# A change to a kernel

A Trainium2 kernel in raw Bass. Each change is traced through the code before it is run; then its result is given, and at the end why.

## The inputs

From the reference program:

~~~python
D_MODEL = 2048
BATCH = 1
SEQ = 256
DEPTH = 1
D_MIX = D_MODEL
HEAD_DIM = 128
ATT_HEADS = (D_MIX // 2) // HEAD_DIM
D_ATT = ATT_HEADS * HEAD_DIM
D_RNN = D_MIX - D_ATT
RNN_BLOCKS = 8
RNN_BLOCK = D_RNN // RNN_BLOCKS
CONV_WIDTH = 4
LRU_C = 8.0
Q_BLOCK = 128
COL_Q = 0
COL_K = COL_Q + D_ATT
COL_V = COL_K + D_ATT
COL_F = COL_V + D_ATT
COL_RX = COL_F + ATT_HEADS
COL_RG = COL_RX + D_RNN
D_IN_PROJ = COL_RG + D_RNN
N_GROUPS = 4
EXPERTS_PER_GROUP = 8
N_EXPERTS = N_GROUPS * EXPERTS_PER_GROUP
TOP_K_INNER = 2
D_EXPERT = D_MODEL // 8
D_PLE = 256
FORGET_BIAS_INIT = 2.0
EPS = 1e-6
N_HEADS_DIFF = 6
N_HEADS_MOBA = 4
N_HEADS_DIL = 6
N_SELF_HEADS = N_HEADS_DIFF + N_HEADS_MOBA + N_HEADS_DIL
W_DIFF = N_HEADS_DIFF * HEAD_DIM
W_MOBA = N_HEADS_MOBA * HEAD_DIM
W_DIL = N_HEADS_DIL * HEAD_DIM
MIX_WIDTH = W_DIFF + W_MOBA + W_DIL
DIFF_QK_DIM = HEAD_DIM // 2
MOBA_BLOCK = 256
MOBA_TOPK = 3
MOBA_Q_CHUNK = 64
DIL_PAIRS = ((128, 1), (512, 4), (2048, 16))
N_MEM = 256
def setup_inputs(seed=0):
    out = dict(first_inputs(seed))
    for name, value in second_inputs(seed + 1).items():
        if name != "x":
            out[name + "_2"] = value
    return out
def setup_inputs(seed=0):
    import zlib
    import numpy as np
    out = dict(_drawn_inputs(seed))
    spreads = {}
    factors = {'mix_norm': 3.053,
     'q_norm': 5.334,
     'k_norm': 5.74,
     'b_rec_gate': 8.0,
     'b_in_gate': 8.0,
     'ple_norm': 8.0,
     'g_mix_2': 3.879,
     'diff_lambda_2': 5.557,
     'diff_subln_2': 6.719,
     'g_cross_2': 8.0,
     'g_mem_2': 8.0,
     'g_ffn_2': 4.649,
     'conv_b_2': 31.081,
     'g_final_2': 7.756}
    for name, (base, spread) in spreads.items():
        noise = np.random.default_rng([zlib.crc32(name.encode()), seed]).standard_normal(out[name].shape)
        drawn = base * np.exp(spread * noise) if base else spread * noise
        out[name] = __import__('jax').numpy.asarray(drawn.astype(out[name].dtype))
    for name, factor in factors.items():
        out[name] = (out[name] * factor).astype(out[name].dtype)
    return out
~~~

## The kernel

This version passes the check below. Parts that the changes do not touch are left out, as marked.

~~~python
import math
from contextlib import ExitStack
import numpy as np
import concourse.bass as bass
from concourse import mybir
F32 = mybir.dt.float32
F32R = mybir.dt.float32r
BF16 = mybir.dt.bfloat16
I32 = mybir.dt.int32
ALU = mybir.AluOpType
ACT = mybir.ActivationFunctionType
AX_X = mybir.AxisListType.X
P = 128
S = 256
TT = S // P
D = 2048
KT = D // P
# ... lines 18 to 20 left out
N_EXPERTS = N_GROUPS * PER_GROUP
D_EXPERT = 256
D_PLE = 256
N_DIFF, N_MOBA, N_DIL = 6, 4, 6
N_SELF = N_DIFF + N_MOBA + N_DIL
N_MEM_HEADS = 4
D_FF = 5632
FF_T = D_FF // P
# ... lines 29 to 37 left out
PAIRS = N_EXPERTS // 2
# ... lines 39 to 41 left out
MAX_OVER = 7
OV_PAIR = PAIRS - 5
# ... lines 44 to 48 left out
STEPS = 6
N_STEPS = STEPS * PAIRS
GROUP = (4, 12, 0, 8)
EARLY, LATE, BEHIND = 4, 5, 6
PLACE = [EARLY, 2, 3, 0, 1, EARLY, BEHIND, LATE, 2, 3, 0, 1]
# ... lines 54 to 59 stand in the diff
BLOCKS2 = ((QK, 6, 768, 768), (QK, 8, 1024, 1024), (VAL, 0, 1536, 1792), (QK, 4, 512, 512), (QK, 10, 1280, 1280), (VAL, 4, 2048, 5376),
           (QK, 12, 2304, 2304), (QK, 16, 2816, 2816), (QK, 14, 2560, 2560), (QK, 18, 3072, 3072), (VAL, 8, 3328, 3584),
           (QK, 20, 3840, 3840), (QK, 26, 4608, 4608), (QK, 22, 4096, 4096), (QK, 28, 4864, 4864), (QK, 24, 4352, 4352),
           (QK, 30, 5120, 5120), (VAL, 12, 5632, 5888))
END2 = tuple(sum(8 if b[0] == VAL else 4 for b in BLOCKS2[:i + 1]) for i in range(len(BLOCKS2)))
# ... lines 65 to 70 stand in the diff
TURN3 = (3, 4, 5, 6)
SCORES2 = {0: 0, 2: 1, 4: 4, 6: 7, 8: 9, 10: 12, 12: 14, 14: 16}
VALUES2 = {0: 2, 4: 5, 6: 10, 12: 17}
NORM2 = 8
V_GAIN = 0
# ... lines 76 to 80 left out
N_VEC = V_CONV2 + 4 * FF_T
DIFF_SCALE = 64 ** -0.5
HEAD_SCALE = 128 ** -0.5
# ... lines 84 to 91 left out
    def at(self, k=0, div=1, mul=1):
        v = (self.n + k) // div * mul
        if self.i is None:
            return v
        assert self.per % div == 0
        turn = self.per // div * mul
        return self.i * turn + (v - self.start * turn)
def program(nc, I, out):
    ctx = ExitStack()
    with ctx:
        def sb(name, shape, dt=F32):
            return ctx.enter_context(nc.sbuf_tensor(name, shape, dt))
        def sem(name):
            return ctx.enter_context(nc.semaphore(name))
# ... lines 106 to 109 left out
        eps = sb("eps", [P, 1])
# ... lines 111 to 113 left out
        ss = sb("ss", [P, TT])
        ss_parts = sb("ss_parts", [P, 2, TT])
        rms = sb("rms", [P, TT])
        rstd2 = sb("rstd2", [P, 2, TT])
# ... lines 118 to 125 left out
        def at(name, kb, shape, dt=F32):
            off = int(kb * 1024)
            assert off + (2 if dt == BF16 else 4) * int(np.prod(shape[1:])) <= size, (name, off, shape, size)
            return nc.alloc_sbuf_tensor_at(name, shape, dt, offset=base + off)
# ... lines 130 to 133 left out
        ring_w = [mw[:, g:g + 4, :] for g in GROUP]
        xhl = at("xhl", 64, [P, 2, KT, S], F32R)
        xh, xl = xhl[:, 0, :, :], xhl[:, 1, :, :]
# ... lines 137 to 142 stand in the diff
        junk_la = at("junk_la", 63, [P, 512])
        junk_lv = at("junk_lv", 47, [P, 512])
        junk_rv = at("junk_rv", 41, [P, 1536])
# ... lines 146 to 237 left out
        hid_t = at("hid_t", 16, [P, 2, P])
# ... lines 239 to 250 left out
        bias = at("bias", 48, [P, N_SELF, S])
# ... lines 252 to 271 left out
        FA = FF_T - 2
# ... lines 273 to 277 left out
        gfin = at("gfin", 2 * FA, [P, D])
        acc = [ctx.enter_context(nc.psum_tensor(f"acc{b}", [P, 1024], F32)) for b in range(2)]
# ... lines 280 to 288 left out
        chunk_used = sem("chunk_used")
# ... lines 290 to 295 left out
        n_ss0, n_ss1, n_rms = sem("n_ss0"), sem("n_ss1"), sem("n_rms")
        n_inv, n_diag, n_early = sem("n_inv"), sem("n_diag"), sem("n_early")
        fin_scaled = sem("fin_scaled")
# ... lines 299 to 322 left out
        w_in_g = [sem(f"w_in_g{r}") for r in range(len(GROUP) + 3)]
        w_used = sem("w_used")
# ... lines 325 to 330 left out
        b_mm, b_f, b_out, b_rows, b_in = (sem(n) for n in ("b_mm", "b_f", "b_out", "b_rows", "b_in"))
        mem_in, km_ready, vm_ready, qc_ready = sem("mem_in"), sem("km_ready"), sem("vm_ready"), sem("qc_ready")
        cv_ready, sil2, af_ready, a_hi, a_lo = (sem(n) for n in ("cv_ready", "sil2", "af_ready", "a_hi", "a_lo"))
# ... lines 334 to 339 stand in the diff
        def rows4(w):
            return w.rearrange("(ko p) n -> p ko n", p=P)
        @block.sync
        def _(sp):
            n = Count()
            def load(pieces):
                r = n.n % RING
                if n.n >= RING:
                    sp.wait_ge(chunk_used, n.at(1 - RING))
                for dst, src in pieces(r):
                    sp.dma_start(dst, src).then_inc(raw_in[r], 16)
# ... lines 351 to 353 left out
            def k2(w, kt, cols):
                return lambda r: [(two_tiles(r)[:, j:j + 1, :], w[:, one(kt, j), cols]) for j in range(2)]
            def two(wa, ca, wb, cb, kt):
                k = slice(kt, kt + 2) if isinstance(kt, int) else bass.ds(kt, 2)
                return lambda r: [(two_tiles(r)[:, :, 0:256], wa[:, k, ca]), (two_tiles(r)[:, :, 256:512], wb[:, k, cb])]
            def k4(w, kt, cols):
                def pieces(r):
                    four = raw[:, r, :].rearrange("p (k n) -> p k n", k=4)
                    return [(four[:, 2 * j:2 * j + 2, :], w[:, kt + 2 * j:kt + 2 * j + 2, cols]) for j in range(2)]
                return pieces
            def one(kt, j):
                return slice(kt + j, kt + j + 1) if isinstance(kt, int) else bass.ds(kt + j, 1)
            w_in = rows4(I["w_in"][0])
            for c in range(RING):
                if c < 4:
                    for t in range(TT):
                        sp.dma_start(h[:, t, c * 512:(c + 1) * 512],
                                     I["x"][0, t * P:(t + 1) * P, c * 512:(c + 1) * 512]).then_inc(x_in[c], 16)
                load(k2(w_in, 2 * c, slice(COL_RX, COL_RX + 512)))
            def in_blocks(c0, first, end):
                with sp.Fori(first, end) as j:
# ... lines 375 to 386 left out
            with sp.Fori(0, 4) as j:
# ... lines 388 to 392 left out
            wu = I["w_expert_up"][0].rearrange("e (p k) n -> p e (k n)", p=P)
            wd = I["w_expert_down"][0].rearrange("e (ko p) n -> p (e ko) n", p=P)
            wgp = I["w_expert_gate"][0].rearrange("e (p k) n -> e p (k n)", p=P)
# ... lines 396 to 407 stand in the diff
                    sp.wait_ge(chunk_used, ND_MOE if r in (0, 1) else ND_MOE - 4)
                m = 4 // len(sources)
                for j, (w, e, c) in enumerate(sources):
                    if j not in parts:
                        continue
                    if step == FIRST_LATE:
                        sp.wait_ge(t_done, 8 * j + 8)
                    dst = ring_w[r][:, m * j:m * j + m, :].rearrange("p a b -> p (a b)")
                    sp.dma_start(dst, w[e, :, m * c * CHUNK:m * (c + 1) * CHUNK]).then_inc(w_in_g[r], 16)
            def overflow():
                sp.wait_ge(ov_list, 1)
                count = sp.value_load(over_i[0:1, 0:1], min_val=0, max_val=MAX_OVER)
                with sp.If(count > 0):
                    with sp.Fori(0, count) as i:
                        ex = sp.value_load(over_i[0:1, bass.ds(i + 1, 1)], min_val=0, max_val=N_EXPERTS - 1)
                        for j in range(4):
                            sp.wait_ge(ov_pe, i * OV_PE + (OV_X + j))
                            w_e = (wg, wu)[j // 2][:, bass.ds(ex, 1), :].rearrange("p e (k n) -> p (e k) n", k=KT)
                            sp.dma_start(ov_w[:, :, :], w_e[:, :, j % 2 * P:j % 2 * P + P]).then_inc(ov_in, 16)
                        for j in range(2):
                            sp.wait_ge(ov_pe, i * OV_PE + (OV_X + 4 + 5 * j))
                            sp.dma_start(ov_w.rearrange("p a b -> p (a b)").rearrange("p (k n) -> p k n", k=2),
# ... lines 430 to 435 stand in the diff
                load_matrix(step)
            load_matrix(6)
            load_matrix(FIRST_LATE, (0,))
            load_matrix(5)
            load_matrix(FIRST_LATE, (1,))
            for step in range(FIRST_LATE + 1, N_STEPS - 2):
                if step == STEPS * OV_PAIR + 5:
                    overflow()
                load_matrix(step)
# ... lines 445 to 451 stand in the diff
            load_columns(0)
            load_columns(1)
            def after_moe(c):
                if c < RING:
                    r = 0 if (ND_MOE + c) % RING >= 4 else 2
                    sp.wait_ge(w_used, max(q for q in range(N_STEPS) if PLACE[q] == r) + 1)
# ... lines 458 to 461 left out
            with sp.Fori(1, 4) as j:
# ... lines 463 to 469 left out
            for kind, _, ca, cb in BLOCKS2:
# ... lines 471 to 495 left out
            with sp.Fori(1, FF_T // 2) as j:
# ... lines 497 to 499 left out
                n.leave(FF_T // 2 - 1)
            w_dn = rows4(I["w_down_2"][0])
            for j in range(4):
# ... lines 503 to 516 stand in the diff
        def _(pool):
            pool.dma_start(ident[:, :], I["ident"]).then_inc(ident_in, 16)
            pool.dma_start(vec[:, :], I["vec"]).then_inc(vec_in, 16)
            pool.wait_ge(n_tp, 3)
# ... lines 521 to 553 left out
            pool.wait_ge(w_used, N_STEPS - 1)
# ... lines 555 to 561 left out
            pool.dma_start(bias[:, :, :], diagonals).then_inc(b_in, 16)
# ... lines 563 to 565 left out
            pool.wait_ge(af_ready, FF_T // 2)
            pool.wait_ge(a_lo, FF_T // 2)
            pool.wait_ge(a_hi, FF_T // 2)
            pool.dma_start(gfin[:, :], I["g_final_2"].rearrange("(a n) -> a n", a=1).broadcast_to((P, D))).then_inc(gf_in, 16)
        V_TILE = [0, 1, 2, 3, 4, 5] + [8, 9, 10, 11] + [6, 7, 12, 13, 14, 15]
        comps2 = [2] * N_DIFF + [1] * (N_MOBA + N_DIL)
        M2 = sum(comps2)
# ... lines 573 to 585 left out
        AT = [dict(units=HEADS1, comps=[1] * HEADS1, causal=True, m0=0, u0=0, t=t1, held=2, **beside_blocks),
              dict(units=N_SELF, comps=comps2, causal=True, m0=M1, u0=HEADS1, t=t2, held=2, **beside_blocks),
              dict(units=N_MEM_HEADS, comps=[1] * N_MEM_HEADS, causal=False, m0=M1 + M2, u0=HEADS1 + N_SELF, t=t3, held=4,
                   score=[acc[1 - V_BANK][:, 0:512], acc[1 - V_BANK][:, 512:1024], ps[0], ps[1]], probs=tp, outs=ps)]
# ... lines 590 to 594 left out
            return [(0, S, 0), (S, 2 * S, 0)]
        def prob_tiles(A):
            if A["causal"]:
# ... lines 598 to 604 stand in the diff
            return ps[0][:, 256:512] if g else acc[1][:, 0:256]
        def rows_of(part, t, kt):
            return x_lo[:, t, kt, :] if part else x_hi[:, kt // 8, t, kt % 8, :]
        USES = KT + 8 * (PAIRS - 1) + PAIRS + 1
        last_sum = [tp[0][:, :], tp[1][:, :], ps[0][:, :], ps[1][:, :], acc[1][:, 0:512], acc[1][:, 512:1024], ps[0][:, :], ps[1][:, :]]
# ... lines 610 to 617 left out
        def _(pe):
# ... lines 619 to 621 left out
            def three(o, wh, wl, ah_, al_, first, last, weights_stationary):
                pairs = ((wh, ah_), (wh, al_), (wl, ah_))
                if not weights_stationary:
                    pairs = ((wh, ah_), (wl, ah_), (wh, al_))
                for j, (w, a) in enumerate(pairs):
                    lhsT, rhs = (w, a) if weights_stationary else (a, w)
                    mm = pe.matmul(o, lhsT, rhs, start=first and j == 0, stop=last and j == 2, skip_group_check=True)
                return mm
            def take():
                b = bl.n % 2
                if bl.i is not None or bl.n >= 2:
                    pe.wait_ge(acc_free[b], bl.at(0, 2))
                bl.n += 1
                return acc[b]
            def chunk(k=2):
                pe.wait_ge(lo_ready, n.at(1))
                s = n.n % RING
                n.n += 1
                return tuple(w[:, s, :].rearrange("p (k n) -> p k n", k=k) for w in (whi, wlo))
# ... lines 641 to 648 left out
            def feature_chunk(o, ahl, c):
                wh, wl = chunk(4)
# ... lines 651 to 653 left out
                mm.then_inc(chunk_used, 1)
# ... lines 655 to 661 left out
            def wide_features(ahl, before, first=0):
# ... lines 663 to 675 left out
                for c, w in ahead:
                    half(w, c, 1).then_inc(chunk_used, 1)
                for c in range(first, KT // 2 - 2):
# ... lines 679 to 681 left out
                    half(w, c, 1).then_inc(chunk_used, 1)
# ... lines 683 to 689 left out
                for c, w in last:
                    half(w, c, 1).then_inc(chunk_used, 1)
            def token_chunk(o, operand, c, chunks=KT // 2):
                wh, wl = chunk()
                for k in range(2):
                    xh_, xl_ = operand(2 * c + k)
                    for t in range(TT):
                        q = slice(t * P, t * P + P)
                        mm = three(o[:, t * 512:(t + 1) * 512], wh[:, k, :], wl[:, k, :], xh_[:, q], xl_[:, q],
                                   c == 0 and k == 0, c == chunks - 1 and k == 1, False)
                mm.then_inc(chunk_used, 1)
# ... lines 701 to 756 left out
            def scored(a, s, operands, scores_extra=None):
                A = AT[a]
# ... lines 759 to 772 left out
            def turned(a, u):
                A = AT[a]
# ... lines 775 to 782 left out
            def valued(a, u, v):
                A = AT[a]
# ... lines 785 to 945 left out
            def gather(kt):
                if kt % 4 == 0:
                    pe.wait_ge(xl_ready, TT * (kt // 4 + 1))
                o = use()
                for m in range(2 * TT):
                    mm = pe.matmul(o[:, :], rows_of(m // TT, m % TT, kt), g_pack[:, m % TT, :], start=m == 0,
# ... lines 952 to 970 left out
            def weights():
                o = use()
                for g in range(PAIRS):
                    for m in range(3 * TT):
# ... lines 975 to 983 stand in the diff
                    pe.wait_ge(x_copied, 4 + 2 * g)
                if g == 0 and c in (0, 1):
                    pe.wait_ge(x_copied, 2 * c + 2)
# ... lines 987 to 999 stand in the diff
                pe.wait_ge(y_ready, 2 * (PAIRS - 1) + (k // 2 + 1 if k < 5 else 4))
                if k == 0:
                    after_uses(pe, USES)
# ... lines 1003 to 1006 left out
                pe.matmul(last_sum[k], GT[:, (PAIRS - 1) % 2, q], yh[:, cs], start=True, stop=False, skip_group_check=True)
                pe.matmul(last_sum[k], GT[:, (PAIRS - 1) % 2, q], yl[:, cs], start=False, stop=True,
                          skip_group_check=True).then_inc(last_done, 1)
            def overflow():
                pe.wait_ge(ov_list, 1)
                count = pe.value_load(over_i[0:1, 0:1], min_val=0, max_val=MAX_OVER)
                with pe.If(count > 0):
# ... lines 1014 to 1022 left out
                    with pe.Fori(0, count) as i:
# ... lines 1024 to 1041 left out
                        for k in range(8):
# ... lines 1043 to 1046 left out
                            for m in range(2):
                                mm = pe.matmul(acc[0][:, k % 2 * 512:k % 2 * 512 + 512],
                                               hid_o[:, m * S + k % 2 * P:m * S + k % 2 * P + P],
                                               w2[:, m * 1024 + k // 2 % 2 * 512:m * 1024 + k // 2 % 2 * 512 + 512], start=m == 0, stop=m == 1,
                                               skip_group_check=True)
                            mm.then_inc(ov_pe, 1)
# ... lines 1053 to 1070 stand in the diff
                g = PAIRS - 1
                pe.wait_ge(hid_lo, g + 1)
                pe.wait_ge(y_ready, 2 * g)
                for c in range(2):
                    step = STEPS * g + 4 + c
                    w = ring_w[PLACE[step]]
                    pe.wait_ge(w_in_g[PLACE[step]], w_landed(step))
                    for b in range(2):
                        n5 = slice(b * 512, b * 512 + 512)
                        for j in range(2):
                            for e in range(2):
                                r = slice(64 * e, 64 * e + 64)
                                mm = pe.matmul(acc[c][r, n5], hid_t[:, j, r], w[:, 2 * e + j, n5], start=j == 0, stop=j == 1,
                                               skip_group_check=True)
                        mm.then_inc(w_used if b else y_half, 1)
# ... lines 1086 to 1222 left out
            for u in range(N_MEM_HEADS):
                valued(2, u, lambda kt: vm[:, kt, u * P:u * P + P])
# ... lines 1225 to 1227 left out
            def parts(c):
# ... lines 1229 to 1234 left out
            tokens(heads3, 2, parts)
            tokens(heads3, 2, parts)
# ... lines 1237 to 1239 left out
            with pe.Fori(1, FF_T // 4) as j:
                n.enter(j, 16, 1)
                bl.enter(j, 4, 1)
                for _ in range(2):
                    features(xhl)
                n.leave(FF_T // 4 - 1)
                bl.leave(FF_T // 4 - 1)
            def ff(k):
                if k < FA:
# ... lines 1249 to 1256 stand in the diff
            n = Count()
            n.end = ND_MOE
            bl = Count()
            steps = Count()
            norms, rows = Count(), Count()
            def split(k):
# ... lines 1263 to 1266 left out
                if n.i is not None or m >= RING:
                    act.wait_ge(chunk_used, n.at(k + 1 - RING))
                act.activation(whi[:, m % RING, :], raw[:, m % RING, :], ACT.Copy).then_inc(hi_ready, 1)
            def consume(k):
                for _ in range(k):
# ... lines 1272 to 1276 left out
            def h_done():
                act.wait_ge(acc_free[0], (bl.n + 1) // 2)
                act.wait_ge(acc_free[1], bl.n // 2)
            def norm_rows(src, junk):
                k = rows.n
                rows.n += 1
                act.activation(junk, src[:, 0, :], ACT.Square, accum_out=ss[:, 0:1]).then_inc(n_ss0, 1)
                act.wait_ge(n_ss1, k + 1)
                act.wait_ge(n_ss0, k + 1)
                act.activation(rms[:, :], ss[:, :], ACT.Sqrt, bias=eps[:, 0:1], scale=1.0 / D).then_inc(n_rms, 1)
            def early_rows(junk):
                act.activation(junk, h[:, 0, 0:1536], ACT.Square, accum_out=ss_parts[:, 0, 0:1]).then_inc(n_early, 1)
            def late_rows(junk):
                k = rows.n
                rows.n += 1
                act.activation(junk, h[:, 0, 1536:D], ACT.Square, accum_out=ss_parts[:, 1, 0:1]).then_inc(n_ss0, 1)
                act.wait_ge(n_ss1, k + 1)
                act.activation(rms[:, :], ss[:, :], ACT.Sqrt, bias=eps[:, 0:1], scale=1.0 / D).then_inc(n_rms, 1)
            def norm_part(hi, g):
                k = norms.n
                act.wait_ge(n_tp, 8 * k + g + 1)
                for j in range(2):
                    kt = 2 * g + j
                    o = act.activation(hi[:, kt, :], tp[g % 2][:, j * S:(j + 1) * S], ACT.Copy,
                                       scale=col(V_GAIN + k * KT + kt))
# ... lines 1302 to 1315 left out
            def exps(a, s):
                A = AT[a]
                sneg, e, _ = A["t"]
                for c in range(A["comps"][s]):
                    m = A["m0"] + sum(A["comps"][:s]) + c
                    act.wait_ge(s_max, m + 1)
                    if c == 0 and s >= A["held"]:
                        act.wait_ge(pt_mm, A["u0"] + s - A["held"] + 1)
                    dst = e[:, s % A["held"], :] if c == 0 else sneg[:, m % 2, :]
                    for t, (c0, c1, _) in enumerate(spans(A)):
                        o = act.activation(dst[:, c0:c1], sneg[:, m % 2, c0:c1], ACT.Exp,
                                           bias=stat[:, m % 2, t:t + 1], scale=-1.0,
                                           accum_out=stat[:, m % 2, 2 + t:3 + t])
                    o.then_inc(s_exp, 1)
            def copied(a, u):
                A = AT[a]
# ... lines 1332 to 1334 left out
                if u >= A["held"]:
                    act.wait_ge(o_mm, A["u0"] + u - A["held"] + 1)
                act.activation(pt[:, u % A["held"], 0:w], bank(A, "probs", u)[:, 0:w], ACT.Copy).then_inc(pt_copy, 1)
# ... lines 1338 to 1369 left out
            act.activation(lru_t[:, 1, :], lru_t[:, 0, :], ACT.Exp, scale=-1.0).then_inc(lam_e, 1)
# ... lines 1371 to 1373 left out
            act.activation(f_hi[:, :], f_raw[:, :], ACT.Copy).then_inc(f_z, 1)
# ... lines 1375 to 1377 left out
            for t in range(RNN_T):
                act.wait_ge(gate_mm, t + 1)
                act.activation(r_t[:, t, :], ps[t % 2][:, 0:S], ACT.Sigmoid, bias=col(V_BREC + t))
                act.activation(i_t[:, t, :], ps[t % 2][:, S:2 * S], ACT.Sigmoid, bias=col(V_BIN + t)).then_inc(gate_read, 1)
# ... lines 1382 to 1386 left out
            def root(b):
                two_t = slice(2 * b, 2 * b + 2)
                act.wait_ge(lru_q, b + 1)
                act.activation(r_t[:, two_t, :], r_t[:, two_t, :], ACT.Sqrt).then_inc(lru_root, 1)
            def squares(b):
# ... lines 1392 to 1394 left out
                act.activation(sq1[:, 4 * b:4 * b + 4, :], qk1[:, 4 * b:4 * b + 4, :], ACT.Square).then_inc(sq_ready, 1)
# ... lines 1396 to 1416 left out
            act.activation(z_y[:, :], z_n[:, :], ACT.Exp, scale=-1.0).then_inc(f_y, 1)
            act.wait_ge(ms_mm, 1)
            act.activation(inv[:, :], ps[0][:, :], ACT.Sqrt, bias=eps[:, 0:1]).then_inc(ms_root, 1)
            consume(2)
            act.wait_ge(inv_ready, 1)
            act.activation(inv_h[:, :], inv[:, :], ACT.Copy).then_inc(inv_hi, 1)
            consume(10)
            bl.n += 2
            def out1(u):
                act.wait_ge(o_mm, u + 1)
                act.activation(o1[:, 0, u, :], bank(AT[0], "outs", u)[:, 0:S], ACT.Copy).then_inc(o_hi, 1)
# ... lines 1428 to 1438 left out
            act.activation(rnn_h[:, 0:6, :], gel[:, 0:6, :], ACT.Copy).then_inc(rnn_hi, 1)
            gelu(slice(6, 8), 1)
            act.wait_ge(rnn_ready, 2)
            act.activation(rnn_h[:, 6:8, :], gel[:, 6:8, :], ACT.Copy).then_inc(rnn_hi, 1)
# ... lines 1443 to 1445 left out
            act.activation(rt_hi[:, :], rt_raw[:, :], ACT.Copy).then_inc(rt_e, 1)
# ... lines 1447 to 1449 left out
            act.activation(pT_h[:, :, :], pT[:, :, :], ACT.Copy).then_inc(rt_e, 1)
            act.wait_ge(wpu_in, 64)
            for b in range(2):
                act.activation(wpu_hi[:, b, :, :], wpu[:, b, :, :], ACT.Copy).then_inc(wpu_split, 1)
# ... lines 1454 to 1467 left out
            act.activation(lgT[:, :], ps[0][:, 0:S], ACT.Copy).then_inc(rt_copy, 1)
            def embedded(b):
                act.wait_ge(emb_mm, b + 1)
                act.activation(upb[:, b, :, :], acc[bl.n % 2][:, :].rearrange("p (t n) -> p t n", t=TT),
                               ACT.Copy).then_inc(acc_free[bl.n % 2], 1)
                bl.n += 1
            act.wait_ge(n_inv, rows.n)
            for half in range(2):
                ks = slice(8 * half, 8 * half + 8)
                for t in range(TT):
                    act.activation(x_hi[:, half, t, :, :], h[:, t, :].rearrange("p (q k) -> p k q", k=KT)[:, ks, :], ACT.Copy,
                                   scale=rstd2[:, 1, t:t + 1]).then_inc(xh_ready, 1)
# ... lines 1480 to 1487 left out
            def gathered(kt):
                act.wait_ge(t_done, tu.n + 1)
                b = tu.n % 3
                act.activation(xp[:, kt, :], slots_tp[b][:, :], ACT.Copy, scale=gain_q[:, kt:kt + 1]).then_inc(t_read[b], 1)
                tu.n += 1
            def evict(g):
                act.wait_ge(w_ready, 1)
                act.wait_ge(w_used, STEPS * (g + 1))
                for b in range(2):
                    act.activation(yh[:, b * 1024:(b + 1) * 1024], acc[b][:, :], ACT.Copy,
                                   scale=w_slot[:, g:g + 1]).then_inc(y_hi, 1)
            def transposed(g):
                b = tu.n % 3
                act.wait_ge(t_done, tu.n + 1)
                act.activation(hid_t[:, :, :].rearrange("p a b -> p (a b)"), slots_tp[b][:, 0:S], ACT.Copy).then_inc(hid_lo, 1)
                act.activation(GT[:, g % 2, :], slots_tp[b][:, S:2 * S], ACT.Copy).then_inc(t_read[b], 1)
# ... lines 1504 to 1506 left out
            def copies(dst, first, ks):
                for e in range(2):
                    act.activation(dst[:, :, e * SLOTS:(e + 1) * SLOTS], xp[:, ks, bass.ds(first[e], SLOTS)],
                                   ACT.Copy).then_inc(x_copied, 1)
# ... lines 1511 to 1521 left out
            def overflow():
                act.wait_ge(ov_list, 1)
                count = act.value_load(over_i[0:1, 0:1], min_val=0, max_val=MAX_OVER)
                with act.If(count > 0):
                    after_uses(act, BEFORE_OV)
                    for k in range(2):
                        act.wait_ge(ov_pe, 1)
                        act.activation(ov_gt[:, 2 * k:2 * k + 2, :].rearrange("p a b -> p (a b)"), tp[k][:, :], ACT.Copy,
                                       scale=0.5).then_inc(ov_act, 1)
# ... lines 1531 to 1536 left out
            for g in range(PAIRS):
# ... lines 1538 to 1541 left out
                if g + 1 < PAIRS:
                    if g >= 2:
                        act.wait_ge(w_used, STEPS * (g - 1) + 4)
# ... lines 1545 to 1547 left out
                act.wait_ge(w_used, STEPS * g + 4)
# ... lines 1549 to 1556 left out
            def evict_last(k):
                if k % 2 == 0:
                    act.wait_ge(y_half, k // 2 + 1)
                else:
                    act.wait_ge(w_used, STEPS * PAIRS - 1 + k // 2)
                act.activation(yh[:, k * 512:(k + 1) * 512], acc[k // 2][:, k % 2 * 512:k % 2 * 512 + 512], ACT.Copy,
                                   scale=w_slot[:, PAIRS - 1:PAIRS]).then_inc(y_hi, 1)
            n.end = N_CHUNKS
            act.wait_ge(w_used, max(q for q in range(N_STEPS) if PLACE[q] == 3) + 1)
# ... lines 1566 to 1579 left out
            for b in range(4):
                if b == 0:
# ... lines 1582 to 1585 left out
                    act.wait_ge(n_inv, rows.n)
# ... lines 1587 to 1593 left out
                act.wait_ge(chunk_used, n.n)
                act.wait_ge(acc_free[b % 2], bl.n // 2)
                for t in range(TT):
                    o = act.activation(gate[:, b % 2, t * 512:(t + 1) * 512], acc[bl.n % 2][:, t * 512:(t + 1) * 512], ACT.Sigmoid,
                                       scale=rstd2[:, (rows.n - 1) % 2, t:t + 1])
# ... lines 1599 to 1608 left out
            def out2(u):
                q, k = tiles2(u)
                act.wait_ge(o_mm, HEADS1 + u + 1)
                if u < N_DIFF:
                    act.wait_ge(o_lo, HEADS1 + u + 1)
                    act.activation(qk2[:, k, :], qk2[:, q, :], ACT.Square).then_inc(o_sq, 1)
                else:
                    act.activation(qkr[:, k, :], bank(AT[1], "outs", u)[:, 0:S], ACT.Copy).then_inc(o_hi, 1)
            def beside_heads(s, half):
                g = s - NORM2
                if half == 0 and 0 <= g < N_DIFF // 2:
                    m = M1 + N_DIFF + s
                    act.wait_ge(ms_mm, 1 + g + 1)
                    act.activation(qk2[:, N_DIFF + 2 * g:N_DIFF + 2 * g + 2, :].rearrange("p a b -> p (a b)"), ps[(m + 1) % 2][:, :],
                                   ACT.Sqrt, bias=eps[:, 0:1]).then_inc(ms_root, 1)
                if half == 0 and 1 <= g <= N_DIFF // 2:
                    act.wait_ge(qk_ready, 8 + g)
                    act.activation(qkr[:, N_DIFF + 2 * g - 2:N_DIFF + 2 * g, :], qk2[:, 2 * g - 2:2 * g, :], ACT.Copy).then_inc(rnn_hi, 1)
# ... lines 1627 to 1640 left out
            def out3(u):
                act.wait_ge(o_mm, HEADS1 + N_SELF + u + 1)
                act.activation(hh_[:, u, :], bank(AT[2], "outs", u)[:, 0:S], ACT.Copy).then_inc(o_hi, 1)
# ... lines 1644 to 1657 left out
            ff = Count()
            def hidden2(dst, first=False):
# ... lines 1660 to 1669 left out
                act.wait_ge(cv_ready, ff.at(1))
                act.activation(cv[:, :, :], cv[:, :, :], ACT.Silu).then_inc(sil2, 1)
                act.wait_ge(af_ready, ff.at(1))
                act.activation(dst, af[:, :, :], ACT.Copy).then_inc(a_hi, 1)
                bl.n += 2
                ff.n += 1
            for t in (0, 2):
                hidden2(ah[:, t:t + 2, :], t == 0)
            with act.Fori(1, FF_T // 4 - 1) as j:
                n.enter(j, 16, 1)
                bl.enter(j, 4, 1)
                ff.enter(j, 2, 1)
                for b in range(2):
                    hidden2(ah[:, bass.ds(j * 4 + 2 * b, 2), :])
                for c in (n, bl, ff):
                    c.leave(FF_T // 4 - 2)
            hidden2(ah[:, FA - 2:FA, :])
            hidden2(xh[:, 0:2, :])
            for b in range(4):
                if b < 3:
                    consume(FF_T // 2)
                else:
                    consume(4)
                    act.wait_ge(acc_free[(bl.n - 1) % 2], (bl.n - 1) // 2 + 1)
                    early_rows(junk_f[:, 0, :])
                    act.activation(warm[:, :], eps[:, :], ACT.Sqrt)
# ... lines 1696 to 1706 stand in the diff
            n.end = ND_MOE
            bl = Count()
            steps = Count()
            norms, rows, spreads = Count(), Count(), Count()
# ... lines 1711 to 1717 left out
            def consume(k):
                for _ in range(k):
# ... lines 1720 to 1724 left out
            def mine():
                dve.wait_ge(dve_step, steps.at())
            def h_done():
                dve.wait_ge(acc_free[0], (bl.n + 1) // 2)
                dve.wait_ge(acc_free[1], bl.n // 2)
            def norm_rows(src, junk, spread=True):
                k = rows.n
                rows.n += 1
                dve.tensor_tensor_reduce(junk, src[:, 1, :], src[:, 1, :], 1.0, 0.0, ALU.mult, ALU.add,
                                         ss[:, 1:2]).then_inc(n_ss1, 1)
                dve.wait_ge(n_rms, k + 1)
                dve.reciprocal(rstd2[:, k % 2, :], rms[:, :]).then_inc(n_inv, 1)
                if spread:
                    dve.wait_ge(n_inv, k + 1)
# ... lines 1739 to 1745 left out
            def late_rows(junk, early):
                k = rows.n
                rows.n += 1
                own(dve.tensor_tensor_reduce(junk, h[:, 1, 1536:D], h[:, 1, 1536:D], 1.0, 0.0, ALU.mult, ALU.add,
                                             ss_parts[:, 1, 1:2]))
                mine()
                dve.wait_ge(n_early, early)
                dve.wait_ge(n_ss0, k + 1)
                dve.tensor_tensor(ss[:, :], ss_parts[:, 0, :], ss_parts[:, 1, :], ALU.add).then_inc(n_ss1, 1)
                dve.wait_ge(n_rms, k + 1)
                dve.reciprocal(rstd2[:, k % 2, :], rms[:, :]).then_inc(n_inv, 1)
# ... lines 1757 to 1763 left out
            def from_rows(dst, used=None, first_half=None):
# ... lines 1765 to 1767 left out
                else:
                    dve.wait_ge(chunk_used, n.at() if used is None else used)
# ... lines 1770 to 1777 left out
            def norm_part(hi, lo, g):
                k = norms.n
                dve.wait_ge(n_hi, 8 * k + g + 1)
                for j in range(2):
                    kt = 2 * g + j
# ... lines 1783 to 1797 left out
            def add_block(cols):
                b = bl.n % 2
                dve.wait_ge(acc_free[1 - b], bl.at(1, 2))
                hh = h[:, :, cols]
                dve.tensor_tensor(hh, acc[b][:, :].rearrange("p (t n) -> p t n", t=TT), hh, ALU.add).then_inc(acc_free[b], 1)
                bl.n += 1
# ... lines 1804 to 1821 left out
            def attend(a, bias_of, scale_of, outputs, fill=lambda s: None, late=False):
                A = AT[a]
# ... lines 1824 to 2000 left out
            def values(b):
                dve.wait_ge(chunk_used, n.n)
# ... lines 2003 to 2021 left out
            dve.reciprocal(inv[:, :], inv[:, :]).then_inc(inv_ready, 1)
# ... lines 2023 to 2048 left out
            def rg_blocks(s):
                if s in (3, 5, 7):
                    late = n.n % 4
# ... lines 2052 to 2063 left out
            for b in range(4):
# ... lines 2065 to 2081 left out
                dve.wait_ge(chunk_used, n.n)
# ... lines 2083 to 2097 left out
            dve.wait_ge(n_inv, rows.n)
# ... lines 2099 to 2258 left out
            def overflow():
                dve.wait_ge(ov_list, 1)
                count = dve.value_load(over_i[0:1, 0:1], min_val=0, max_val=MAX_OVER)
                with dve.If(count > 0):
                    after_uses(dve, BEFORE_OV)
                    with dve.Fori(0, count) as i:
# ... lines 2265 to 2268 left out
                        dve.tensor_tensor(hid_o, hid_o, acc[1][:, :], ALU.mult).then_inc(ov_dve, 1)
# ... lines 2270 to 2296 left out
            def evict_last(first, count=2):
                for k in range(first, first + count):
                    dve.wait_ge(y_hi, 2 * (PAIRS - 1) + k + 1)
# ... lines 2300 to 2358 left out
            def projected():
                kind, t, _, _ = BLOCKS2[ev.n]
# ... lines 2361 to 2365 left out
                dve.wait_ge(chunk_used, used)
# ... lines 2367 to 2408 left out
            def add_one(b):
                consume(8)
                dve.wait_ge(chunk_used, n.n)
                add_block(slice(b * 512, b * 512 + 512))
            def add_last(b):
                dve.wait_ge(chunk_used, n.n)
# ... lines 2415 to 2439 left out
            dve.wait_ge(chunk_used, n.n)
# ... lines 2441 to 2448 left out
            for b in range(4):
# ... lines 2450 to 2453 left out
                dve.wait_ge(chunk_used, n.n)
# ... lines 2455 to 2457 left out
            ff = Count()
            cs = Count()
            def hidden2(t0, hi, lo, first=False):
# ... lines 2461 to 2490 left out
                if ff.i is not None or ff.n:
                    dve.wait_ge(a_hi, ff.at())
                    dve.wait_ge(a_lo, ff.at())
                from_rows(af[:, :, :])
                dve.wait_ge(sil2, ff.at(1))
                rows_done()
                dve.tensor_tensor(af[:, :, :], cv[:, :, :], af[:, :, :], ALU.mult).then_inc(af_ready, 1)
                dve.wait_ge(a_hi, ff.at(1))
# ... lines 2499 to 2502 left out
            with dve.Fori(1, FF_T // 4 - 1) as j:
                for c, k in ((n, 16), (bl, 4), (ff, 2), (cs, 8), (steps, 4)):
# ... lines 2505 to 2508 left out
                for c in (n, bl, ff, cs, steps):
                    c.leave(FF_T // 4 - 2)
            hidden2(FA - 2, ah[:, FA - 2:FA, :], al[:, FA - 2:FA, :])
            hidden2(FA, xh[:, 0:2, :], xl[:, 0:2, :])
            def weighted(t):
                own(dve.tensor_tensor(h[:, t, 0:1536], h[:, t, 0:1536], gfin[:, 0:1536], ALU.mult))
            for b in range(4):
                if b < 3:
                    consume(FF_T // 2)
                else:
                    consume(4)
                    rows_done()
                    early_rows(junk_f[:, 1, :])
                    consume(4)
                    dve.wait_ge(gf_in, 16)
                    dve.wait_ge(n_early, 2)
                    weighted(0)
                    consume(4)
# ... lines 2527 to 2542 stand in the diff
PLE_END = ((_BLOCKS + 1) // 2, _BLOCKS // 2)
def _bucket(d):
    if d < 16:
        return max(d, 0)
    return min(16 + int(math.log(d / 16) / math.log(2048 / 16) * 16), 31)
def _constants():
# ... lines 2549 to 2559 left out
    for m, d in enumerate(dist):
        onehot[_bucket(int(d)), m] = 1.0
    c["onehot"] = onehot
    scale = np.array([DIFF_SCALE] * N_DIFF + [HEAD_SCALE] * (N_MOBA + N_DIL), np.float64)
    c["iscale"] = (1.0 / scale).astype(np.float32)[:, None]
# ... lines 2565 to 2578 left out
def kernel(**inputs):
# ... lines 2580 to 2593 left out
    def rows(x):
# ... lines 2595 to 2607 left out
~~~

## The check

Each version is built for the chip and then run in the instruction-level simulator with its race detector on. The run must end, and the outputs must be finite and agree with the reference within bounds. A version can fail by a data race, a semaphore race, a deadlock, NaN or inf, wrong values, a read of memory that it has not written, or a refusal by the build. The simulator fills memory that was never written with NaN and refuses most reads of bytes that still belong to an earlier tile.

## Change 1, to the kernel above

~~~diff
--- before.py
+++ after.py
@@ -54,6 +54,7 @@
 FIRST_LATE = PLACE.index(LATE)
 PLACE += [PLACE[6 + (s - 6) % 6] for s in range(len(PLACE), N_STEPS)]
 FIRST_PAIR = (0, 2, 1, 3)
+WHOLE = range(5, PAIRS - 1)
 QK_ORDER = (0, 4, 1, 5, 2, 6, 3, 7)
 FILL1 = (1, 2, 2, 2, 2, 2, 2, 1, 1, 1)
 QK, VAL = 0, 1
@@ -65,6 +66,8 @@
 FIRST2 = 7
 FILL2 = (6, 6, 6, 6, 6, 6, 5, 5, 7, 7, 4, 4, 4, 4, 5, 2, 2, 2)
 LAG2 = 3
+HELD = 4
+FIN = 1280
 RUN_ON = 6
 MADE2 = 6
 MADE1 = 6
@@ -137,6 +140,7 @@
         xp = at("xp", 64, [P, KT, PACK])
         junk_f = at("junk_f", 66, [P, TT, 1536])
         ring_size = 96 * 1024
+        fin = at("fin", 84, [P, TT, 512])
         base, size = base + ring_size, size - ring_size
         hs = at("hs", 0, [P, TT, D])
         junk_ra = at("junk_ra", 57, [P, 1536])
@@ -334,6 +338,7 @@
         rt_pad = sem("rt_pad")
         ple_prod, conv2 = sem("ple_prod"), sem("conv2")
         gf_in, fin_ready, out_done = sem("gf_in"), sem("fin_ready"), sem("out_done")
+        last_rows, fin_added, fin_gain = sem("last_rows"), sem("fin_added"), sem("fin_gain")
         block = ctx.enter_context(nc.Block())
         def col(c, n=1):
             return vec[:, c:c + n]
@@ -396,12 +401,16 @@
             wup = I["w_expert_up"][0].rearrange("e (p k) n -> e p (k n)", p=P)
             wdp = I["w_expert_down"][0].rearrange("e (p j) n -> e p (j n)", p=P)
             assert n.n == ND_MOE
+            def used_up(step):
+                if step // STEPS in WHOLE:
+                    return step // 2 * 2 + 2
+                return step + 1
             def load_step(step, sources, parts):
                 r = PLACE[step]
                 earlier = [q for q in range(step) if PLACE[q] == r]
                 assert r != EARLY or step < STEPS
                 if earlier:
-                    sp.wait_ge(w_used, earlier[-1] + 1)
+                    sp.wait_ge(w_used, used_up(earlier[-1]))
                 elif r == BEHIND:
                     sp.wait_ge(upb_out, 64)
                 elif r != LATE:
@@ -430,6 +439,9 @@
                                          wd[:, bass.ds(ex * 2, 2), j * 1024:j * 1024 + 1024]).then_inc(ov_in, 16)
             def load_matrix(step, parts=(0, 1)):
                 g, i = step // STEPS, step % STEPS
+                if g in WHOLE:
+                    load_step(step, [((wgp, wup, wdp)[i // 2], 2 * g + i % 2, 0)], parts)
+                    return
                 c = i if g else (FIRST_PAIR + (4, 5))[i]
                 load_step(step, [((wgp, wup, wdp)[c // 2], e, c % 2) for e in (2 * g, 2 * g + 1)], parts)
             for step in range(5):
@@ -445,7 +457,7 @@
             def load_columns(c):
                 step = N_STEPS - 2 + c
                 r = PLACE[step]
-                sp.wait_ge(w_used, max(q for q in range(N_STEPS - 2) if PLACE[q] == r) + 1)
+                sp.wait_ge(w_used, used_up(max(q for q in range(N_STEPS - 2) if PLACE[q] == r)))
                 for e in range(2):
                     w_e = wdp[N_EXPERTS - 2 + e, :, :].rearrange("p (j c n) -> p j c n", j=2, c=2)
                     sp.dma_start(ring_w[r][:, 2 * e:2 * e + 2, :], w_e[:, :, c, :]).then_inc(w_in_g[r], 16)
@@ -503,14 +515,12 @@
                 for c in range(FF_T // 2):
                     load(k2(w_dn, 2 * c, slice(j * 512, j * 512 + 512)))
             assert n.n == N_CHUNKS
-            sp.wait_ge(fin_ready, 1)
-            sp.dma_start(out[0, 0:P, 0:1536], h[:, 0, 0:1536]).then_inc(out_done, 16)
-            sp.wait_ge(fin_ready, 2)
-            sp.dma_start(out[0, 0:P, 1536:D], h[:, 0, 1536:D]).then_inc(out_done, 16)
-            sp.wait_ge(fin_scaled, 1)
-            sp.dma_start(out[0, P:2 * P, 0:1536], h[:, 1, 0:1536]).then_inc(out_done, 16)
-            sp.wait_ge(fin_ready, 3)
-            sp.dma_start(out[0, P:2 * P, 1536:D], h[:, 1, 1536:D]).then_inc(out_done, 16)
+            for t in range(TT):
+                rows_t = slice(t * P, t * P + P)
+                sp.wait_ge(fin_ready, t + 1)
+                sp.dma_start(out[0, rows_t, 0:FIN], h[:, t, 0:FIN]).then_inc(out_done, 16)
+                sp.wait_ge(fin_scaled, t + 1)
+                sp.dma_start(out[0, rows_t, FIN:D], h[:, t, FIN:D]).then_inc(out_done, 16)
             sp.wait_ge(out_done, 64)
         M1 = HEADS1
         @block.gpsimd
@@ -598,7 +608,7 @@
                 return [(0, P, 0), (P, 2 * P, 0), (2 * P, 3 * P, 0)]
             return [(0, P, 0), (S, S + P, 0), (P, S, 0), (S + P, 2 * S, 0)]
         def w_landed(step):
-            return 32 * PLACE[:step + 1].count(PLACE[step])
+            return sum(16 if q // STEPS in WHOLE else 32 for q in range(step + 1) if PLACE[q] == PLACE[step])
         def pair_cols(g):
             return slice(g * P, g * P + P)
         def up_out(g):
@@ -975,9 +985,18 @@
                         mm = pe.matmul(o[:, 2 * g:2 * g + 2], G[:, m % TT, pair_cols(g)], c3[:, m // TT, m % TT, 2 * g:2 * g + 2],
                                        start=m == 0, stop=m == 3 * TT - 1, skip_group_check=True)
                 mm.then_inc(t_done, 1)
+            def weights_of(g, i):
+                step = STEPS * g + i
+                if g not in WHOLE:
+                    pe.wait_ge(w_in_g[PLACE[step]], w_landed(step))
+                    return [ring_w[PLACE[step]][:, 2 * e:2 * e + 2, :] for e in range(2)]
+                slots = [step - i % 2 + e for e in range(2)]
+                if i % 2 == 0:
+                    for q in slots:
+                        pe.wait_ge(w_in_g[PLACE[q]], w_landed(q))
+                return [ring_w[PLACE[q]][:, i % 2 * 2:i % 2 * 2 + 2, :] for q in slots]
             def gate_up(g, i):
                 step = STEPS * g + i
-                w = ring_w[PLACE[step]]
                 c = i if g else FIRST_PAIR[i]
                 if g and c == 0:
                     pe.wait_ge(hid_ready, g)
@@ -987,13 +1006,13 @@
                 if g == 0 and c == 0:
                     for b in range(2):
                         pe.wait_ge(acc_free[b], bl.n // 2)
-                pe.wait_ge(w_in_g[PLACE[step]], w_landed(step))
+                w_e = weights_of(g, i)
                 for k in range(8):
                     for e in range(2):
                         r = slice(64 * e, 64 * e + 64)
                         x_e = xg_turn[g % 2][:, c % 2 * 8 + k, r] if g else xg_first[c % 2][:, k, r]
                         mm = pe.matmul((up_out(g) if c // 2 else ps[0][:, 0:256])[r, :], x_e,
-                                       w[:, 2 * e + k // 4, k % 4 * 256:(k % 4 + 1) * 256], start=c % 2 == 0 and k == 0,
+                                       w_e[e][:, k // 4, k % 4 * 256:(k % 4 + 1) * 256], start=c % 2 == 0 and k == 0,
                                        stop=c % 2 == 1 and k == 7, skip_group_check=True)
                 mm.then_inc(w_used, 1)
             def last_scatter(k):
@@ -1053,18 +1072,17 @@
                         pe.wait_ge(ov_dve, i * OV_DVE + OV_DVE)
             def down(g, j):
                 step = STEPS * g + 4 + j
-                w = ring_w[PLACE[step]]
                 if j == 0:
                     pe.wait_ge(hid_lo, g + 1)
                     if g:
                         pe.wait_ge(y_ready, 2 * g)
-                pe.wait_ge(w_in_g[PLACE[step]], w_landed(step))
+                w_e = weights_of(g, 4 + j)
                 for c in range(2):
                     for b in range(2):
                         for e in range(2):
                             r = slice(64 * e, 64 * e + 64)
                             n5 = slice(b * 512, b * 512 + 512)
-                            mm = pe.matmul(acc[c][r, n5], hid_t[:, j, r], w[:, 2 * e + c, n5], start=j == 0, stop=j == 1,
+                            mm = pe.matmul(acc[c][r, n5], hid_t[:, j, r], w_e[e][:, c, n5], start=j == 0, stop=j == 1,
                                            skip_group_check=True)
                 mm.then_inc(w_used, 1)
             def last_down():
@@ -1249,8 +1267,24 @@
                     return ah[:, k, :], al[:, k, :]
                 return xh[:, k - FA, :], xl[:, k - FA, :]
             tokens(ff, FF_T // 2, lambda c: pe.wait_ge(a_lo, c + 1))
-            for _ in range(3):
+            for _ in range(2):
                 tokens(ff, FF_T // 2)
+            o = take()
+            for c in range(FF_T // 2 - HELD):
+                token_chunk(o, ff, c, FF_T // 2)
+            held = [chunk() for _ in range(HELD)]
+            for t in range(TT):
+                q = slice(t * P, t * P + P)
+                for i, (wh, wl) in enumerate(held):
+                    for k in range(2):
+                        kt = FF_T - 2 * HELD + 2 * i + k
+                        xh_, xl_ = ff(kt)
+                        mm = three(o[:, t * 512:(t + 1) * 512], wh[:, k, :], wl[:, k, :], xh_[:, q], xl_[:, q], False,
+                                   kt == FF_T - 1, False)
+                    if t == TT - 1:
+                        mm.then_inc(chunk_used, 1)
+                if t == 0:
+                    mm.then_inc(last_rows, 1)
             assert n.n == N_CHUNKS
         @block.scalar
         def _(act):
@@ -1696,11 +1730,16 @@
                     consume(FF_T // 2 - 4)
                 bl.n += 1
             assert n.n == N_CHUNKS
-            h_done()
-            late_rows(junk_f[:, 0, 0:512])
-            act.wait_ge(n_inv, rows.n)
-            act.activation(h[:, 1, 0:1536], h[:, 1, 0:1536], ACT.Copy,
-                           scale=rstd2[:, (rows.n - 1) % 2, 1:2]).then_inc(fin_scaled, 1)
+            for t in range(TT):
+                act.wait_ge(fin_added, t + 1)
+                act.activation(junk_f[:, t, 0:512], h[:, t, 1536:D], ACT.Square, accum_out=ss_parts[:, 1, t:t + 1]).then_inc(n_ss0, 1)
+                act.wait_ge(n_ss1, rows.n + t + 1)
+                act.activation(rms[:, t:t + 1], ss[:, t:t + 1], ACT.Sqrt, bias=eps[:, 0:1], scale=1.0 / D).then_inc(n_rms, 1)
+                act.wait_ge(fin_gain, t + 1)
+                act.wait_ge(n_inv, rows.n + t + 1)
+                scale = rstd2[:, rows.n % 2, t:t + 1]
+                act.activation(h[:, t, FIN:1536], h[:, t, FIN:1536], ACT.Copy, scale=scale)
+                act.activation(h[:, t, 1536:D], fin[:, t, :], ACT.Copy, scale=scale).then_inc(fin_scaled, 1)
         @block.vector
         def _(dve):
             n = Count()
@@ -2527,16 +2566,26 @@
                     mine()
                     weighted(1)
                     consume(FF_T // 2 - 12)
-                dve.wait_ge(chunk_used, n.n)
-                add_block(slice(b * 512, b * 512 + 512))
-            h_done()
-            late_rows(junk_f[:, 1, 0:512], 2)
-            dve.wait_ge(n_inv, rows.n)
-            rstd = lambda t: rstd2[:, (rows.n - 1) % 2, t:t + 1]
-            dve.tensor_scalar(h[:, 0, 0:1536], h[:, 0, 0:1536], rstd(0), None, ALU.mult).then_inc(fin_ready, 1)
+                if b < 3:
+                    dve.wait_ge(chunk_used, n.n)
+                    add_block(slice(b * 512, b * 512 + 512))
             for t in range(TT):
-                dve.scalar_tensor_tensor(h[:, t, 1536:D], h[:, t, 1536:D], rstd(t), gfin[:, 1536:D], ALU.mult,
-                                         ALU.mult).then_inc(fin_ready, 1)
+                if t == 0:
+                    dve.wait_ge(last_rows, 1)
+                else:
+                    dve.wait_ge(chunk_used, n.n)
+                late = h[:, t, 1536:D]
+                dve.tensor_tensor(late, acc[bl.n % 2][:, t * 512:(t + 1) * 512], late, ALU.add).then_inc(fin_added, 1)
+                dve.wait_ge(fin_added, t + 1)
+                dve.tensor_tensor(fin[:, t, :], late, gfin[:, 1536:D], ALU.mult).then_inc(fin_gain, 1)
+                mine()
+                dve.wait_ge(n_ss0, rows.n + t + 1)
+                dve.tensor_tensor(ss[:, t:t + 1], ss_parts[:, 0, t:t + 1], ss_parts[:, 1, t:t + 1], ALU.add).then_inc(n_ss1, 1)
+                dve.wait_ge(n_rms, rows.n + t + 1)
+                rstd = rstd2[:, rows.n % 2, t:t + 1]
+                dve.reciprocal(rstd, rms[:, t:t + 1]).then_inc(n_inv, 1)
+                dve.wait_ge(n_inv, rows.n + t + 1)
+                dve.tensor_scalar(h[:, t, 0:FIN], h[:, t, 0:FIN], rstd, None, ALU.mult).then_inc(fin_ready, 1)
 LAM_INIT = 0.8 - 0.6 * math.exp(-0.3 * 0)
 AT_EMBED = 18 + 4
 _BLOCKS = AT_EMBED + 4 + 4
~~~

### Trace

**1. The diff in order.**
- Constants: `WHOLE = range(5, 15)`, `HELD = 4`, `FIN = 1280`.
- SBUF: `fin` at 84 KiB, [P, 2, 512] fp32, 4 KiB.
- Semaphores: `last_rows`, `fin_added`, `fin_gain`.
- SP: `used_up` gives the release counts. For pairs in `WHOLE`, `load_matrix` loads one expert's whole matrix per step. `load_columns` uses `used_up`.
- SP tail: four output DMAs, split at column 1280.
- `w_landed`: 16 per whole step, 32 otherwise.
- PE: `weights_of` in `gate_up` and `down`. The last FF block holds four chunks and finishes token tile 0 first.
- ACT and DVE: the final norm runs per token tile.

**2. Layout of a whole slot.** Is the right weight read? `load_step` with one source has `m = 4`, c = 0, so rows 0..3 get `w[e, :, 0:4*CHUNK]`. The two-source form filled two rows with `2*CHUNK`, so a row is one CHUNK.
- Gate and up: the reader takes row `i % 2 * 2 + k // 4`, columns `k % 4 * 256`. For i=1, k=5 that is row 3, columns 256..511, which is kt 13. `x_e` uses `c % 2 * 8 + k` = 13. Equal.
- Down: `wdp` is `p (j n)`, so j=0 holds rows 0,1 and j=1 holds rows 2,3. `w_e[e][:, c, n5]` with i = 4+j is row 2j+c. Correct.
- `slots = step - i % 2 + e` gives expert e, matching `2 * g + i % 2` at load.

**3. Landing counts.** From step 6 on, slots follow step mod 6: 6, 5, 2, 3, 0, 1. Slot 6 holds steps 6, 12, 18, 24 (32 each), 30..84 (ten at 16) and 90 (32). `w_landed(30)` = 144, `w_landed(84)` = 288, `w_landed(90)` = 320. SP posts one DMA per whole step and two otherwise, so the sums agree. For steps 94 and 95 `load_columns` posts 32, as counted. Can a wait be met by a later load? The next load of a slot waits for its use, so only one load is in flight per semaphore and slot, and each wait asks for the full total.

**4. Release counts.** Both even and odd steps of a whole matrix read both slots. `step // 2 * 2 + 2` gives 32 for steps 30 and 31, the count after step 31. Load 36 waits 32, load 37 waits 32. Load 30 waits `used_up(24)` = 25, since pair 4 is not whole. Load 90 waits `used_up(84)` = 86. `load_columns(0)` waits 90 for step 88, and so does `load_columns(1)` for step 89. The other printed waits that ask for a slot's last step `+ 1`, `after_moe` (slots 0 and 2) and ACT's slot 3, have a last step in pair 15, so `+ 1` stays right there.

**5. Deadlock in the ring.** PE step 30 needs loads 30 and 31, whose waits are 25 and 26, both already passed. Load 36 needs PE steps 30 and 31 only. The overflow call sits before load 71, and `down(11, 0)` now needs load 71 as well as 70. Can PE's overflow lie after that wait? PE's call is left out. However, overflow writes `acc[0]` with `start=m == 0`, and `down` keeps partial sums in `acc` from j=0 to j=1, so it cannot sit between the two. After `down(11, 1)` it would already have waited on load 71, behind SP's overflow. It therefore precedes `down(11, 0)`, and the added wait makes no cycle.

**6. PE's omitted wait at odd steps.** At i odd there is no wait on `w_in_g`. The even step just before waited for both slots in the same instruction stream, and the slots are not reloaded until after the odd step. The wait is covered.

**7. Held chunks.** FF_T // 2 = 22. `token_chunk` runs c = 0..17 with start at c=0, k=0 and no stop, since stop needs c = 21. The four `chunk()` calls take 18..21. kt runs 36..43, with stop at 43. Each chunk increments `chunk_used` once, at t=1, so the total stays N_CHUNKS. Do four unreleased chunks fit? RING is left out, but `(ND_MOE + c) % RING >= 4` is meaningful only for RING of at least 5. The last chunk's split needs `chunk_used` at N − RING, and PE has given N − 4. No stall follows. Each `mm` carries one increment.

**8. PSUM.** The acc tile is [P, 1024] fp32, two 2 KiB banks. DVE reads columns 0:512 after `last_rows` while PE writes 512:1024, another bank. The Trainium skill's PSUM page says different banks do not collide, and `first_mm` clears only its own bank. Tile 1 is read after `chunk_used` reaches N.

**9. Memory of `fin`.** 84..88 KiB lies inside `xl` (80..96 KiB), as tiles 4..7. The last FF block reads `xl[:, 0:2]`, 80..82 KiB. `junk_f` is 66..78 KiB. `gfin` is placed after `base` moves by 96 KiB. Earlier feature matmuls that read all of `xl` precede `last_rows` on PE, and DVE waits for it before its first write. No live reader remains.

**10. DVE tail, t=0, with R = rows.n.** Add in place (one PSUM input), `fin_added` 1, own wait, then `fin[:, 0, :]` written, `fin_gain` 1. `mine()` covers `weighted` and DVE's `early_rows`. `n_early` 2 was awaited earlier, so `ss_parts[:, 0, 0]` is ready. Then `n_ss0` R+1, `n_ss1` R+1, `n_rms` R+1, `n_inv` R+1, and the scale of columns 0:1280 after a wait on `n_inv`. t=1 uses R+2 throughout. The removed `late_rows` no longer bumps `rows.n`, and both engines use the un-bumped value, with parity R % 2 on both.

**11. ACT tail.** It waits `fin_added`, squares the late columns, waits `n_ss1`, takes the root, then waits `fin_gain` and `n_inv`. Could its write of `h[:, t, 1536:D]` overtake DVE's read for `fin`? `fin_gain` closes that. Columns 1280:1536 were weighted by DVE, and `n_ss1` follows DVE's `mine()`. `junk_f[:, 1, 0:512]` is now written by ACT where DVE's `early_rows` wrote. DVE's `mine()` before `weighted(1)` precedes `fin_added` 2, so that is ordered. DVE's columns 0:1280 are disjoint, as are the [P, 1] columns of `ss`, `rms` and `rstd2`.

**12. Cycle and output.** Besides PE's `last_rows`, DVE t=0 needs only ACT t=0, and ACT's t=0 copies need only DVE t=0. No wait points back. `fin_scaled` sits on the second copy, and ACT's queue is strict FIFO, so the first copy is ahead of it. SP waits 1 then 2 on each semaphore. Four DMAs make `out_done` 64 and cover 0:1280 and 1280:2048 of both tiles. Removing `h_done` leaves no printed wait on the `acc_free` increment that is no longer made.

**13. Values.** Late columns become (h · g) · rstd and early ones (h · g) · rstd. The square is taken before the gain. Same mathematics.

**14. Weighing.** No fault is found. The riskiest new access is ACT overwriting `h[:, t, 1536:D]` while DVE still needs it, closed by `act.wait_ge(fin_gain, t + 1)`. Next is the shared use of paired slots, closed by `used_up`. What remains open is left-out text: RING, the semaphore total and PE's pair loop. The forecast is a pass.

Verdict before the run: it passes the check (chance of passing: 88 in 100).

### Result

The version passed the check. It also gave the right result on a Trainium2 chip.

## Why change 1 passed

A near version failed with a data race:

~~~text
RaceCondition: Single-core race (core 0)
WRITE(mw_52) without proper synchronization with prior op READ(mw_52) which is PE instruction #3583, but this WRITE is only synchronized with PE instructions through #3582. The current op is SDMA packets on HWDGE queue of SP (qSPDynamicHW) engines 0,1,2,3,4,5,6,7,8,9,10,11,12,13,14,15 (#361 on engine 0).
Prior Instruction I-6426 :  PE Matmult out=[dt.float32@acc0_set:[[1024, 64], [1, 512]]] in=[dt.float32@mw_52_set+6144:[[16384, 128], [1, 512]], dt.float32@hid_t_159_set+128:[[256, 128], [1, 64]]] start_tensor_calc=False stop_tensor_calc=True tile_size=(128, 64) tile_position=(0, 0) 
[cut]
~~~

From that version to this one:

~~~diff
--- before.py
+++ after.py
@@ -458,5 +458,5 @@
                 step = N_STEPS - 2 + c
                 r = PLACE[step]
-                sp.wait_ge(w_used, max(q for q in range(N_STEPS - 2) if PLACE[q] == r) + 1)
+                sp.wait_ge(w_used, used_up(max(q for q in range(N_STEPS - 2) if PLACE[q] == r)))
                 for e in range(2):
                     w_e = wdp[N_EXPERTS - 2 + e, :, :].rearrange("p (j c n) -> p j c n", j=2, c=2)
~~~

The riskiest place is the reuse of a ring slot after a whole-matrix pair. `weights_of` makes each odd step read both slots of its pair (`slots = [step - i % 2 + e for e in range(2)]`), so an even step's slot is still read one step later. `used_up` covers this by returning `step // 2 * 2 + 2`.

The near version left `load_columns` at the plain `+ 1`. For step 94 the slot is 0 and its last earlier step is 88, in pair 14, which is in `WHOLE`. The old wait asks for 89, the count after `down(14, 0)`. `down(14, 1)` still reads slot 0, so the DMA may overwrite it. `used_up(88)` gives 90. For step 95, slot 1 and step 89 give 90 either way, so only the first of the two loads was exposed.

The message fits exactly. Slot 0 starts at row 4 of `mw`, and offset 6144 is row 6, that is local row 2, with j=1, c=0. `hid_t` at +128 is j=1, and `stop_tensor_calc=True` with `acc0` agrees. PE #3583 is likely the first matmul of `down(14, 1)`, one past the synchronized #3582. The deciding rule comes from the code: a slot is free only after the last step that reads it. The message confirms it.

The trace in hindsight. Step 4 decided it: it computed 90 for both column loads, against 89 for the first in the near version. Step 14 ranked the paired slots only second, after `fin_gain`.

Step 5 inferred where PE's overflow call stands, step 7 the size of RING, and step 9 that no other tenant of `fin`'s bytes is live; all three rest partly on left-out lines. Step 12 takes the first ACT copy as finished from strict FIFO, while the increment sits on the second copy; the Trainium skill's FIFO wording does not spell out write completion. The result settles these doubts for the simulator and the chip run reported. Whether the near version's race corrupts a chip run was not run.

To carry over. When a change makes one step read slots loaded for its neighbour, recompute every release count for those slots, including a separate loader for the final pair, from the last step that reads the slot.
